# A change to a kernel

A Trainium2 kernel in Tile. Each change is traced through the code before it is run; then its result is given, and at the end why.

## The inputs

From the reference program:

~~~python
D_MODEL = 2048
BATCH = 1
SEQ = 256
DEPTH = 1
DEC_BATCH = 8
DEC_SEQ = 1
PAST_LEN = 2048
PAGE_SIZE = 128
N_MLSTM_HEADS = 4
MLSTM_DK = D_MODEL // 8
MLSTM_DV = D_MODEL // 4
MLSTM_QK = N_MLSTM_HEADS * MLSTM_DK
MLSTM_V = N_MLSTM_HEADS * MLSTM_DV
MLSTM_CHUNK = 64
HEAD_DIM = 64
N_Q_HEADS = D_MODEL // HEAD_DIM
N_KV_HEADS = 4
GROUP = N_Q_HEADS // N_KV_HEADS
ATT_Q = N_Q_HEADS * HEAD_DIM
ATT_KV = N_KV_HEADS * HEAD_DIM
WINDOW = 128
ROT_DIM = HEAD_DIM // 4
ROPE_THETA = 500000.0
D_FF = 11 * D_MODEL // 4
CONV_WIDTH = 3
EPS = 1e-6
D_IN = 2 * MLSTM_QK + 2 * MLSTM_V + 2 * N_MLSTM_HEADS + ATT_Q + 2 * ATT_KV + 2 * D_MODEL
kernel_name = "hybrid_mlstm_swa_sink_convffn_step"
_drawn_inputs = setup_inputs
def setup_inputs(seed: int = 0) -> dict:
    key = jax.random.key(seed)
    ks = jax.random.split(key, 24)
    f32 = jnp.float32
    L = DEPTH
    def nrm(k, shape, s):
        return jax.random.normal(k, shape, f32) * s
    return {
        "x_prompt": nrm(ks[0], (BATCH, SEQ, D_MODEL), 1.0),
        "x_sample": nrm(ks[1], (DEC_BATCH, DEC_SEQ, D_MODEL), 1.0),
        "state_mlstm_c": nrm(ks[2], (L, DEC_BATCH, N_MLSTM_HEADS, MLSTM_DV, MLSTM_DK), 0.1),
        "state_mlstm_n": nrm(ks[3], (L, DEC_BATCH, N_MLSTM_HEADS, MLSTM_DK), 0.1),
        "state_mlstm_m": nrm(ks[4], (L, DEC_BATCH, N_MLSTM_HEADS), 0.5),
        "cache_swa_k": nrm(ks[5], (L, DEC_BATCH, WINDOW, N_KV_HEADS, HEAD_DIM), 1.0),
        "cache_swa_v": nrm(ks[6], (L, DEC_BATCH, WINDOW, N_KV_HEADS, HEAD_DIM), 1.0),
        "state_ffn_conv": nrm(ks[7], (L, DEC_BATCH, CONV_WIDTH - 1, 2 * D_FF), 1.0),
        "g_pre_mix": 1.0 + nrm(ks[8], (L, D_MODEL), 0.05),
        "w_in": nrm(ks[9], (L, D_MODEL, D_IN), D_MODEL ** -0.5),
        "b_if": jnp.concatenate([-1.0 + nrm(ks[10], (L, N_MLSTM_HEADS), 0.1),
                                 3.0 + nrm(ks[11], (L, N_MLSTM_HEADS), 0.1)], axis=-1),
        "attn_sinks": nrm(ks[12], (L, N_Q_HEADS), 0.5),
        "w_branch_a": nrm(ks[13], (L, MLSTM_V, D_MODEL), MLSTM_V ** -0.5),
        "w_branch_b": nrm(ks[14], (L, ATT_Q, D_MODEL), ATT_Q ** -0.5),
        "w_out": nrm(ks[15], (L, D_MODEL, D_MODEL), D_MODEL ** -0.5),
        "g_post_mix": 1.0 + nrm(ks[16], (L, D_MODEL), 0.05),
        "g_pre_ffn": 1.0 + nrm(ks[17], (L, D_MODEL), 0.05),
        "w_up": nrm(ks[18], (L, D_MODEL, 2 * D_FF), D_MODEL ** -0.5),
        "w_conv": nrm(ks[19], (L, CONV_WIDTH, 2 * D_FF), CONV_WIDTH ** -0.5),
        "b_conv": nrm(ks[20], (L, 2 * D_FF), 0.02),
        "w_down": nrm(ks[21], (L, D_FF, D_MODEL), D_FF ** -0.5),
        "g_post_ffn": 1.0 + nrm(ks[22], (L, D_MODEL), 0.05),
    }
def setup_inputs(seed=0):
    import zlib
    import numpy as np
    out = dict(_drawn_inputs(seed))
    spreads = {}
    factors = {'attn_sinks': 4.85, 'b_conv': 3.44}
    for name, (base, spread) in spreads.items():
        noise = np.random.default_rng([zlib.crc32(name.encode()), seed]).standard_normal(out[name].shape)
        drawn = base * np.exp(spread * noise) if base else spread * noise
        out[name] = __import__('jax').numpy.asarray(drawn.astype(out[name].dtype))
    for name, factor in factors.items():
        out[name] = (out[name] * factor).astype(out[name].dtype)
    return out
~~~

## The kernel

This version passes the check below. Parts that the changes do not touch are left out, as marked.

~~~python
from contextlib import ExitStack
import numpy as np
import concourse.bacc as bacc
import concourse.bass as bass
import concourse.tile as tile
from concourse import mybir
from concourse.bass_utils import run_bass_kernel_spmd
F32 = mybir.dt.float32
F32R = mybir.dt.float32r
AF = mybir.ActivationFunctionType
ALU = mybir.AluOpType
AX = mybir.AxisListType
NOSYNC = mybir.DependencyInfo(mybir.DependencyClass.NoSync, mybir.DependencyReason.DATA)
PSUM = bass.MemoryType.PSUM
D = 2048
TP = 256
NB = 8
NT = TP + NB
KT = D // 128
DFF = 5632
FT = DFF // 128
EPS = 1e-6
PAST = 2048
NEG = -1.0e30
C_COS, C_SIN, C_MASK, C_UO, C_MGT, C_NEG3, C_SNK, C_SNKS, C_LEN = 0, 264, 528, 912, 1168, 1296, 1680, 1712, 1714
F_W, F_PAST, F_LEN = 0, 88 * 4, 88 * 4 + 88 * 16
def build(tc, a, o):
    nc = tc.nc
    V, S, G, T = nc.vector, nc.scalar, nc.gpsimd, nc.tensor
    with ExitStack() as ctx:
        wp = ctx.enter_context(tc.tile_pool(name="wp", bufs=3))
        up = ctx.enter_context(tc.tile_pool(name="up", bufs=28))
        cp = ctx.enter_context(tc.tile_pool(name="cp", bufs=6))
        kp = ctx.enter_context(tc.tile_pool(name="kp", bufs=1))
        tp = ctx.enter_context(tc.tile_pool(name="tp", bufs=2))
        pa = ctx.enter_context(tc.tile_pool(name="pa", bufs=4, space=PSUM))
        pm = ctx.enter_context(tc.tile_pool(name="pm", bufs=4, space=PSUM))
        dr = ctx.enter_context(tc.tile_pool(name="dr", bufs=1, space=bass.MemoryType.DRAM))
        def u(dt=F32, shape=(128, 4, NT), nm="u"):
            return up.tile(list(shape), dt, tag="u", name=nm)
        def cslot(shape, nm="cs"):
            return cp.tile(list(shape), F32, tag="c", name=nm)
        def bank(nm="m"):
            return pm.tile([128, 512], F32, tag="m", name=nm)
        def tmp(nm, shape=(128, NT), bufs=2, tag=None, dt=F32):
            return tp.tile(list(shape), dt, tag=tag or nm, name=nm, bufs=bufs)
        running, waiting = [], []
        clock = [0, 0]
        latest, chain, marks = [None, None, None], [], []
        def paced(ins, first):
            tc.add_manual_dep(ins.ins, first.ins.name, NOSYNC, reason="paced")
        def step():
            clock[0] += 1
            if waiting and clock[0] >= clock[1]:
                gen, gap = waiting.pop(0)
                clock[1] = clock[0] + gap
                running.append(gen)
            for gen in list(running):
                if next(gen, 1):
                    running.remove(gen)
        def launch(gen, gap=0):
            waiting.append((gen, gap))
        def drain():
            while running or waiting:
                clock[1] = 0
                step()
        def product(src, n, xh, xl, K, cuts=None, ahead=None, behind=()):
            ps = [pa.tile([128, 512], F32, tag="a", name="acc") for _ in range(n)]
            if cuts is None:
                cuts = list(range(0, K, 8 // n)) + [K]
            for k0, k1 in zip(cuts, cuts[1:]):
                kn = k1 - k0
                if ahead:
                    ahead(k0, k1)
                with tc.high_priority(0 if ahead else 4000):
                    raw = wp.tile([128, 8, 128], F32, tag="raw", name="raw")
                    wh = wp.tile([128, 8, 128], F32R, tag="wh", name="wh")
                    wl = wp.tile([128, 8, 128], F32R, tag="wl", name="wl")
                    m = n * kn
                    nc.sync.dma_start(out=raw[:, :m, :].rearrange("p (n k) c -> p n k c", n=n),
                                      in_=src[:, :, k0:k0 + kn, :].rearrange("n p k c -> p n k c"))
                    latest[0] = S.copy(out=wh[:, :m, :], in_=raw[:, :m, :])
                    latest[1] = V.tensor_sub(out=wl[:, :m, :], in0=raw[:, :m, :], in1=wh[:, :m, :].bitcast(F32))
                    if k0 == 4:
                        for w, b in zip(latest, behind):
                            paced(w, b)
                for i in range(n):
                    for k in range(kn):
                        kt, w = k0 + k, i * kn + k
                        h, l = xh[kt // 4][:, kt % 4, :], xl[kt // 4][:, kt % 4, :]
                        T.matmul(ps[i][:, :NT], wh[:, w, :], h, start=kt == 0, stop=False)
                        T.matmul(ps[i][:, :NT], wh[:, w, :], l, start=False, stop=False)
                        latest[2] = T.matmul(ps[i][:, :NT], wl[:, w, :], h, start=False, stop=kt == K - 1)
                marks.append(latest[2])
                if kn == 8:
                    step()
            return [p[:, :NT] for p in ps]
        def group(n, xh, xl, chunk):
            ps = [pa.tile([128, 512], F32, tag="a", name="acc") if i < 4 else bank("acc") for i in range(n)]
            for kt in range(KT):
                wh, wl = chunk(kt)
                h, l = xh[kt // 4][:, kt % 4, :], xl[kt // 4][:, kt % 4, :]
                for i in range(n):
                    T.matmul(ps[i][:, :NT], wh[:, i, :], h, start=kt == 0, stop=False)
                    T.matmul(ps[i][:, :NT], wh[:, i, :], l, start=False, stop=False)
                    latest[2] = T.matmul(ps[i][:, :NT], wl[:, i, :], h, start=False, stop=kt == KT - 1)
                marks.append(latest[2])
            return [p[:, :NT] for p in ps]
        def one(src, j, xh, xl, K=KT):
            return product(src[j:j + 1], 1, xh, xl, K)[0]
        def split(hi, lo, src):
            S.copy(out=hi, in_=src)
            V.tensor_sub(out=lo, in0=src, in1=hi.bitcast(F32))
        xh, xl = [u(F32R, nm="xh") for _ in range(4)], [u(F32R, nm="xl") for _ in range(4)]
        xr = [u(nm="xr") for _ in range(4)]
        gv = kp.tile([128, 4, 16], F32, name="gv")
        WT = a["w_in"]
        T_QM, T_KM, T_VM, T_OM, T_QA, T_KA, T_GA, T_GB = 0, 8, 16, 32, 48, 64, 68, 84
        onec = kp.tile([128, 1], F32, name="onec")
        V.memset(onec, 1.0)
        epsc = kp.tile([128, 1], F32, name="epsc")
# ... lines 122 to 126 left out
        for i in range(18):
            T.matmul(wb[:, :NT], warm[:, 0:128], warm, start=i == 0, stop=i == 17)
        def squares(ps, sq, k, n, after=None):
            for t, t0 in enumerate((0, 128, NT - 128)):
                mm = T.matmul(ps[:, t:t + 1], sq[:, t0:t0 + 128], onec, start=k == 0 and t == 0,
                              stop=k == n - 1 and t == 2, skip_group_check=True)
                if after:
                    paced(mm, after)
        pend = []
        xacc = u(shape=(128, 2, NT), nm="xacc")
        def flush_squares():
            for k0, k1 in pend:
                xc = xr[k0 // 4][:, k0 % 4:k0 % 4 + k1 - k0, :]
                if k1 <= 2:
                    S.activation(out=xacc[:, k0:k1, :], in_=xc, func=AF.Square)
                else:
                    sq = u(shape=(128, 2, NT), nm="sq")
                    S.activation(out=sq, in_=xc, func=AF.Square)
                    V.tensor_add(out=xacc, in0=xacc, in1=sq)
            pend.clear()
        def load_x(k0, k1):
            nc.sync.dma_start(out=xr[k0 // 4][:, k0 % 4:k0 % 4 + k1 - k0, :], in_=a["x"][:, k0:k1, :])
            if k0 == 0:
                nc.sync.dma_start(out=gv, in_=a["g"])
            for k in range(k0, k1):
                xk, gk = xr[k // 4][:, k % 4, :], gv[:, 0, k:k + 1]
                hi, lo = xh[k // 4][:, k % 4, :], xl[k // 4][:, k % 4, :]
                S.activation(out=hi, in_=xk, func=AF.Copy, scale=gk)
                V.scalar_tensor_tensor(out=lo, in0=xk, scalar=gk, in1=hi.bitcast(F32),
                                       op0=ALU.mult, op1=ALU.subtract)
            flush_squares()
            pend.append((k0, k1))
        psk = product(WT[T_KA:T_KA + 4], 4, xh, xl, KT, [0, 1, 2, 4, 6, 8, 10, 12, 14, 16], load_x)
        flush_squares()
        kc = kp.tile([128, 256], F32, name="kc")
        ident, ones = kc[:, 0:128], kc[:, 128:256]
        kt_ = kp.tile([128, C_LEN], F32, tag="kbig", name="katt")
        bif = kp.tile([4, 2], F32, name="bif")
        ms = kp.tile([8, 4], F32, name="ms")
        d8 = kp.tile([8, 8], F32, name="d8")
# ... lines 167 to 173 left out
        UO = kt_[:, C_UO:C_UO + 256]
        snk, snks = kt_[:, C_SNK:C_SNK + 32], kt_[:, C_SNKS:C_SNKS + 1]
        kr_ = kp.tile([128, 768], F32R, tag="sA", name="kr_")
        Mgt_r, NEG_r, id_r, ones_r = kr_[:, 0:128], kr_[:, 128:512], kr_[:, 512:640], kr_[:, 640:768]
        V.tensor_copy(out=kr_[:, 0:512], in_=kt_[:, C_MGT:C_MGT + 512])
        V.tensor_copy(out=kr_[:, 512:768], in_=kc)
        def rstd_from(sqs, nm, ahead=5000, after=()):
            with tc.high_priority(ahead):
                ps = bank("rs")
                for i, sq in enumerate(sqs):
                    squares(ps, sq, i, len(sqs), after[i] if i < len(after) else None)
                q = tmp("rq", (128, 16), tag="rq")
                r, w = q[:, 0:3], q[:, 3:6]
                first = S.activation(out=r, in_=ps[:, 0:3], func=AF.Sqrt, scale=1.0 / D, bias=epsc)
                V.reciprocal(out=r, in_=r)
                V.scalar_tensor_tensor(out=w, in0=r, scalar=-0.5 / D, in1=r, op0=ALU.mult, op1=ALU.mult)
                V.scalar_tensor_tensor(out=w, in0=ps[:, 0:3], scalar=D * EPS, in1=w, op0=ALU.add, op1=ALU.mult)
                chain[:] = [first, V.scalar_tensor_tensor(out=r, in0=w, scalar=1.5, in1=r, op0=ALU.add, op1=ALU.mult)]
                pb = bank("rb")[:, :NT]
                T.matmul(pb[:, 256:NT], r[:, 2:3].to_broadcast([128, 128]), ident[:, 120:128], start=True, stop=True)
                for t in range(2):
                    T.transpose(pb[:, 128 * t:128 * t + 128], r[:, t:t + 1].to_broadcast([128, 128]), ident)
                if not nm:
                    return pb
                sb = kp.tile([128, NT], F32, tag="rstd", name=nm)
                S.copy(out=sb, in_=pb)
                return sb
        def load_sqrt(src):
            S.activation(out=tmp("w1", (128, 1)), in_=src, func=AF.Sqrt)
        rstd = rstd_from([xacc[:, 0, :], xacc[:, 1, :]], "rstd")
        rot = list(range(8, 16)) + list(range(0, 8)) + list(range(16, 32))
        V.tensor_mul(out=cosT, in0=cosT, in1=rstd)
        V.tensor_mul(out=sinT, in0=sinT, in1=rstd)
        def rope(dst, src):
            kr, sh = tmp("kr", tag="t1"), tmp("sh", tag="t2")
            V.stream_shuffle(out=sh, in_=src, mask=rot)
            V.tensor_mul(out=kr, in0=src, in1=cosT)
            G.tensor_mul(out=sh, in0=sh, in1=sinT)
            G.tensor_add(out=dst, in0=kr, in1=sh)
        KZh, KZl = ([u(F32R, (128, 2, 2, 256), nm) for _ in range(2)] for nm in ("KZh", "KZl"))
        VHL = u(F32R, (128, 2, 4, 128), "VHL")
        kraw, kro = u(nm="kraw"), u(nm="kro")
        kvs = kp.tile([128, 4, NB], F32, name="kvs")
# ... lines 217 to 230 left out
        G.dma_start(out=o["k_new"], in_=kro[:, 0:2, 128:NT])
# ... lines 232 to 239 left out
        G.dma_start(out=o["v_new"], in_=kro[:, 2:4, 128:NT])
        V.tensor_copy(out=kvs, in_=kro[:, :, TP:NT])
# ... lines 242 to 245 left out
        def half(g, q4, Qh, Ql):
# ... lines 247 to 288 left out
            for sl in range(3):
                b = bank("pt")
                for hq in range(4):
                    src = P0[:, hq, :] if sl == 2 else P1[:, hq, 128 * sl:128 * sl + 128]
                    T.transpose(b[:, 128 * hq:128 * hq + 128], src, ident)
                t = u(F32R, (128, 2, 512), "PT")
# ... lines 295 to 401 left out
        ps = pa.tile([128, 512], F32, tag="a", name="acc")[:, :NT]
        for k0 in (0, 8):
            with tc.high_priority(4000):
                raw = wp.tile([128, 8, 128], F32, tag="raw", name="raw")
                wg = wp.tile([128, 8, 128], F32R, tag="wh", name="wh")
                nc.sync.dma_start(out=raw, in_=a["w_gate"][0, :, k0:k0 + 8, :])
                latest[0] = S.copy(out=wg, in_=raw)
                latest[1] = V.tensor_sub(out=wg[:, :, 64:128], in0=raw[:, :, 64:128], in1=wg[:, :, 64:128].bitcast(F32))
            for kt in range(k0, k0 + 8):
                for x, xs_ in enumerate((xh, xl)):
                    T.matmul(ps, wg[:, kt - k0, :], xs_[kt // 4][:, kt % 4, :], start=kt + x == 0, stop=kt + x == KT)
            step()
        gr, gt = u(nm="gr"), u(nm="gt")
        R_I, R_LF = gr[0:4, 0, :], gr[0:4, 1, :]
        t0, t1, t2, t3 = (gt[0:4, i, :] for i in range(4))
        rows = kp.tile([128, 4, 256], F32R, tag="sB", name="rows")
# ... lines 418 to 420 left out
        V.tensor_add(out=R_I, in0=ps[0:4, :], in1=t1)
        V.tensor_mul(out=R_I, in0=R_I, in1=rstd[0:4, :])
        V.tensor_scalar(out=R_I, in0=R_I, scalar1=bif[:, 0:1], scalar2=None, op0=ALU.add)
        V.tensor_add(out=t0, in0=ps[32:36, :], in1=t2)
        V.tensor_mul(out=t0, in0=t0, in1=rstd[0:4, :])
        gc = kp.tile([128, 4, 4], F32, name="gc")
        gch = kp.tile([128, 2, 4], F32R, name="gch")
        gcl = kp.tile([128, 2, 4], F32, name="gcl")
        sel = kp.tile([128, 4, 128], F32R, tag="sC", name="sel")
        for h in range(4):
            V.tensor_copy(out=sel[:, h, :], in_=ident[:, h:h + 1].to_broadcast([128, 128]))
        wd = kp.tile([128, 2, 4, 8], F32, name="wd")
        st = kp.tile([8, 4, 4], F32, name="st")
        mnew, wi, dc, em = (st[:, i, :] for i in range(4))
        def gates():
# ... lines 436 to 463 left out
            gs = kp.tile([8, 2, 4], F32, name="gs")
# ... lines 465 to 467 left out
            lfm = kp.tile([8, 4], F32, name="lfm")
# ... lines 469 to 475 left out
            dx = kp.tile([8, 2, 4, 8], F32, name="dx")
# ... lines 477 to 493 left out
        kqd = dr.tile([4, NB, 512], F32, name="kqd")
        ns = up.tile([8, 4, 256], F32, tag="u", name="ns")
        G.dma_start(out=ns, in_=a["n"])
        hmh, hml, wvs, finals = [], [], [], []
        hS = kp.tile([128, 16, NB], F32, name="hS")
        oS = kp.tile([128, 16, NB], F32, name="oS")
        rds = kp.tile([128, 4, NB], F32, name="rds")
        wv = kp.tile([128, 16, NB], F32, name="wv")
        def qk_products(hd):
            qk = u(nm="qk")
            for i in range(2):
                ps = one(WT, T_QM + 2 * hd + i, xh, xl)
                V.tensor_mul(out=qk[:, i, :], in0=ps, in1=rstd)
            for i in range(2):
                ps = one(WT, T_KM + 2 * hd + i, xh, xl)
                V.scalar_tensor_tensor(out=qk[:, 2 + i, :], in0=ps, scalar=0.0625, in1=rstd,
                                       op0=ALU.mult, op1=ALU.mult)
            return qk
        def decay(hd, qk, box):
            b = bank("kq8")
            for i in range(4):
                T.transpose(b[0:8, 128 * i:128 * i + 128], qk[:, i, TP:NT], ident)
            k8 = u(shape=(128, 1056), nm="k8")
            kq8, nj = k8[0:8, 0:512], k8[0:8, 512:768]
            V.tensor_copy(out=kq8, in_=b[0:8, :])
            G.dma_start(out=kqd[hd], in_=kq8)
            b = bank("ktk")
            for t in range(2):
                for i in range(2):
                    T.transpose(b[:, 256 * t + 128 * i:256 * t + 128 * i + 128],
                                qk[:, 2 + i, 128 * t:128 * t + 128], ident)
            ktk = u(shape=(128, 2, 256), nm="ktk")
            S.copy(out=ktk, in_=b.rearrange("p (t d) -> p t d", t=2))
            wk = u(F32R, (128, 1024), nm="wk")
            Bh, Bl = wk[:, 0:384], wk[:, 384:768]
            for dst, src in ((Bh, gch.bitcast(F32)), (Bl, gcl)):
                V.tensor_scalar(out=dst[:, 0:256], in0=UO, scalar1=src[:, 0, hd:hd + 1], scalar2=None, op0=ALU.mult)
                V.tensor_scalar(out=dst[:, 256:384], in0=UO[:, 0:128], scalar1=src[:, 1, hd:hd + 1], scalar2=None,
                                op0=ALU.mult)
            yield
            yield
            Gb, Sb = bank("G"), bank("S")
            T.matmul(Gb[:, 0:384], Mgt_r, Bh, start=True, stop=False)
            T.matmul(Gb[:, 0:384], Mgt_r, Bl, start=False, stop=False)
            T.matmul(Gb[:, 0:384], id_r, NEG_r, start=False, stop=False)
            T.matmul(Gb[:, 128:256], ones_r, Bh[:, 256:384], start=False, stop=False)
            T.matmul(Gb[:, 128:256], ones_r, Bl[:, 256:384], start=False, stop=False)
            for x in range(2):
                T.matmul(Gb[:, 0:256], sel[:, hd, :], rows[:, x, :], start=False, stop=False)
            for x in range(2):
                T.matmul(Gb[:, 256:384], sel[:, hd, :], rows[:, x, 128:256], start=False, stop=x == 1)
            for i in range(2):
                T.matmul(Sb[:, 0:256], qk[:, 2 + i, 0:128], qk[:, i, 0:256], start=i == 0, stop=i == 1)
            for i in range(2):
                T.matmul(Sb[:, 256:384], qk[:, 2 + i, 128:256], qk[:, i, 128:256], start=i == 0, stop=i == 1)
            W = u(shape=(128, 1024), nm="W")
            ST, rden = W[:, 384:768], W[:, 768:1024]
            S.activation(out=W[:, 0:256], in_=Gb[:, 0:256], func=AF.Exp, bias=gc[:, 0, hd:hd + 1])
            S.activation(out=W[:, 256:384], in_=Gb[:, 256:384], func=AF.Exp, bias=gc[:, 1, hd:hd + 1])
            V.tensor_mul(out=ST, in0=W[:, 0:384], in1=Sb[:, 0:384])
            Rh, Rl = u(F32R, (128, 896), "Rh"), u(F32R, (128, 896), "Rl")
            split(Rh[:, 0:256], Rl[:, 0:256], ST[:, 0:256])
            split(Rh[:, 512:640], Rl[:, 512:640], ST[:, 256:384])
            for t, (c0, wc) in enumerate(((256, 255), (640, 383))):
                hi, lo, wc = Rh[:, c0:c0 + 256], Rl[:, c0:c0 + 256], W[:, wc:wc + 1]
                S.activation(out=hi, in_=ktk[:, t, :], func=AF.Copy, scale=wc)
                V.scalar_tensor_tensor(out=lo, in0=ktk[:, t, :], scalar=wc, in1=hi.bitcast(F32),
                                       op0=ALU.mult, op1=ALU.subtract)
            nh = ns[:, hd, :]
            dn = tmp("dn", (8, 12))
            den, dd = dn[:, 0:1], dn[:, 4:12]
            V.tensor_scalar(out=nh, in0=nh, scalar1=dc[:, hd:hd + 1], scalar2=None, op0=ALU.mult)
            V.scalar_tensor_tensor(out=nh, in0=kq8[:, 256:512], scalar=wi[:, hd:hd + 1], in1=nh,
                                   op0=ALU.mult, op1=ALU.add)
            V.tensor_tensor_reduce(out=nj, in0=nh, in1=kq8[:, 0:256], scale=1.0, scalar=0.0, op0=ALU.mult,
                                   op1=ALU.add, accum_out=den)
            S.activation(out=den, in_=den, func=AF.Abs)
            V.tensor_max(out=den, in0=den, in1=em[:, hd:hd + 1])
            V.reciprocal(out=den, in_=den)
            V.tensor_scalar(out=dd, in0=d8, scalar1=den, scalar2=None, op0=ALU.mult)
            yield
            yield
            Db, nb = bank("den"), bank("n")
            for x, r in enumerate((Rh, Rl)):
                T.matmul(Db[:, 0:256], ones_r, r[:, 0:256], start=x == 0, stop=False)
                T.matmul(Db[:, 128:256], ones_r, r[:, 512:640], start=False, stop=x == 1)
            for x in range(2):
                T.matmul(Db[:, 256:512], sel[:, hd, :], rows[:, 2 + x, :], start=x == 0, stop=x == 1)
            for x, r in enumerate((Rh, Rl)):
                for c0 in (256, 640):
                    T.matmul(nb[:, 0:256], ones_r, r[:, c0:c0 + 256], start=x == 0 and c0 == 256,
                             stop=x == 1 and c0 == 640)
            T.matmul(nb[:, 256:264], ones[0:8, :], dd, start=True, stop=True)
            V.tensor_copy(out=rds[:, hd, :], in_=nb[:, 256:264])
            nf = k8[0:1, 768:1024]
            V.tensor_copy(out=nf, in_=nb[0:1, 0:256])
            G.dma_start(out=o["n_p"][hd:hd + 1, :], in_=nf)
            S.activation(out=rden, in_=Db[:, 0:256], func=AF.Abs)
            V.tensor_max(out=rden, in0=rden, in1=Db[:, 256:512])
            V.reciprocal(out=rden, in_=rden)
            box += [Rh, Rl, rden]
        def memory(hd, vT, box):
            vh, vl = u(F32R, (128, 2, 512), "vh"), u(F32R, (128, 2, 512), "vl")
            for t in range(2):
                b = bank("vtk")
                for i in range(4):
                    T.transpose(b[:, 128 * i:128 * i + 128], vT[:, i, 128 * t:128 * t + 128], ident)
                split(vh[:, t, :], vl[:, t, :], b)
            V.tensor_mul(out=wv[:, 4 * hd:4 * hd + 4, :], in0=vT[:, :, TP:NT],
                         in1=wd[:, 0, hd, :].unsqueeze(1).to_broadcast([128, 4, 8]))
            wvs.append(hd)
            yield
            while len(box) < 3:
                yield
            Rh, Rl, rden = box[:3]
            late = hd == 3
            h = u(shape=(128, 4, 256), nm="h")
            cf = None if late else u(shape=(128, 4, 256), nm="cf")
            yield
            terms = ((vh, Rh), (vh, Rl), (vl, Rh))
            for j in range(4):
                b = bank("nc")
                dv = slice(128 * j, 128 * j + 128)
                n = 256 if late else 512
                for x, (vv, r) in enumerate(terms):
                    T.matmul(b[:, 0:n], vv[:, 0, dv], r[:, 0:n], start=x == 0, stop=False)
                    T.matmul(b[:, 128:n], vv[:, 1, dv], r[:, 512:384 + n], start=False, stop=x == 2)
                V.tensor_mul(out=h[:, j, :], in0=b[:, 0:256], in1=rden)
                if not late:
                    S.copy(out=cf[:, j, :], in_=b[:, 256:512])
                yield
            def final():
                cf = u(shape=(128, 4, 256), nm="cf")
                for j in range(0, 4, 2):
                    b = bank("cf")
                    for i in range(2):
                        dv = slice(128 * (j + i), 128 * (j + i) + 128)
                        for x, (vv, r) in enumerate(terms):
                            for t, c0 in enumerate((256, 640)):
                                T.matmul(b[:, 256 * i:256 * i + 256], vv[:, t, dv], r[:, c0:c0 + 256],
                                         start=x + t == 0, stop=x + t == 3)
                    S.copy(out=cf[:, j:j + 2, :], in_=b.rearrange("p (i d) -> p i d", i=2))
                G.dma_start(out=o["c_p"][hd], in_=cf)
            if late:
                finals.append(final)
            else:
                G.dma_start(out=o["c_p"][hd], in_=cf)
            while len(box) < 4:
                yield
            so = box[3]
            V.tensor_mul(out=h, in0=h, in1=so[:, :, 0:TP])
            split(hmh[hd][:, :, 0:TP], hml[hd][:, :, 0:TP], h)
        nums = [kp.tile([128, 4, NB], F32, name=f"num{h}") for h in range(2)]
        def load_state(i):
            hd, bi = divmod(i, NB)
            if bi % 2 == 0:
                kb = cslot((128, 2, 512), "kb")
                G.dma_start(out=kb, in_=kqd[hd, bi:bi + 2, :].partition_broadcast(128))
                kbs.append(kb)
            Ct = cslot((128, 4, 256), "Ct")
            G.dma_start(out=Ct, in_=a["c"][hd, bi])
            cts.append(Ct)
        kbs, cts = [], []
        def states():
            for i in range(4 * NB):
                hd, bi = divmod(i, NB)
                num = nums[hd % 2]
                while len(wvs) <= hd:
                    yield
                if i == 0:
                    load_state(0)
                    for _ in range(3):
                        yield
                if i + 1 < 4 * NB:
                    while len(wvs) <= (i + 1) // NB:
                        yield
                    load_state(i + 1)
                kb, Ct = kbs[i // 2][:, bi % 2, :], cts[i]
                paced(S.activation(out=Ct, in_=Ct, func=AF.Copy, scale=wd[:, 1, hd, bi:bi + 1]), latest[0])
                for j in range(4):
                    V.scalar_tensor_tensor(out=Ct[:, j, :], in0=kb[:, 256:512], scalar=wv[:, 4 * hd + j, bi:bi + 1],
                                           in1=Ct[:, j, :], op0=ALU.mult, op1=ALU.add)
                    cj = tmp("cj", (128, 256), tag="t2")
                    V.tensor_tensor_reduce(out=cj, in0=Ct[:, j, :], in1=kb[:, 0:256], scale=1.0, scalar=0.0,
                                           op0=ALU.mult, op1=ALU.add, accum_out=num[:, j, bi:bi + 1])
                G.dma_start(out=o["c_s"][hd, bi], in_=Ct)
                if bi == NB - 1:
                    V.tensor_mul(out=hS[:, 4 * hd:4 * hd + 4, :], in0=num,
                                 in1=rds[:, hd, :].unsqueeze(1).to_broadcast([128, 4, 8]))
                for _ in range(3):
                    yield
            V.tensor_mul(out=hS, in0=hS, in1=oS)
            for hd in range(4):
                split(hmh[hd][:, :, TP:NT], hml[hd][:, :, TP:NT], hS[:, 4 * hd:4 * hd + 4, :])
        qk = qk_products(0)
        drain()
        for c in range(4):
            paced(S.activation(out=Bp[c], in_=Bp[c], func=AF.Sigmoid), latest[0])
        boxes = [[] for _ in range(4)]
        running.append(decay(0, qk, boxes[0]))
        for j in range(16):
            ps = one(a["wb"], j, hah, hal)
            V.tensor_mul(out=Bp[j // 4][:, j % 4, :], in0=ps, in1=Bp[j // 4][:, j % 4, :])
        running.append(states())
        for hd in range(4):
            if hd:
                qk = qk_products(hd)
                running.append(decay(hd, qk, boxes[hd]))
            vT = u(nm="vT")
            for i in range(4):
                ps = one(WT, T_VM + 4 * hd + i, xh, xl)
                V.tensor_mul(out=vT[:, i, :], in0=ps, in1=rstd)
            hmh.append(u(F32R, nm="hmh"))
            hml.append(u(F32R, nm="hml"))
            running.append(memory(hd, vT, boxes[hd]))
            so = u(nm="so")
            for i in range(4):
                ps = one(WT, T_OM + 4 * hd + i, xh, xl)
                V.tensor_mul(out=so[:, i, :], in0=ps, in1=rstd)
            S.activation(out=so, in_=so, func=AF.Sigmoid)
            V.tensor_copy(out=oS[:, 4 * hd:4 * hd + 4, :], in_=so[:, :, TP:NT])
            boxes[hd].append(so)
        ga = []
        for c in range(4):
            t = u(nm="ga")
            for i in range(4):
                ps = one(WT, T_GA + 4 * c + i, xh, xl)
                V.tensor_mul(out=t[:, i, :], in0=ps, in1=rstd)
            S.activation(out=t, in_=t, func=AF.Sigmoid)
            ga.append(t)
        drain()
        G.dma_start(out=o["n_s"], in_=ns)
        xs = []
        for c in range(4):
            t = cslot((128, 4, NT), "xs")
            G.dma_start(out=t, in_=a["x"][:, 4 * c:4 * c + 4, :])
            xs.append(t)
        fk = kp.tile([128, F_LEN], F32, tag="kbig", name="fk")
        G.dma_start(out=fk, in_=a["fk"])
        cw = fk[:, 0:352].rearrange("p (f w) -> p f w", w=4)
        past = fk[:, F_PAST:F_LEN].rearrange("p (f b w) -> p f b w", b=NB, w=2)
        pc = kp.tile([128, 88, NB], F32, tag="sA", name="pc")
        up_p = kp.tile([128, 88, 2], F32, tag="sC", name="up_p")
        pc2 = u(shape=(128, 88, NB), nm="pc2")
        G.tensor_mul(out=pc, in0=past[:, :, :, 0], in1=cw[:, :, 0:1].to_broadcast([128, 88, NB]))
        G.tensor_mul(out=pc2, in0=past[:, :, :, 1], in1=cw[:, :, 1:2].to_broadcast([128, 88, NB]))
        G.tensor_add(out=pc, in0=pc, in1=pc2)
        G.tensor_copy(out=past[:, :, :, 0], in_=past[:, :, :, 1])
        mxh, mxl = [], []
        for c in range(4):
            hi, lo = u(F32R, nm="mxh"), u(F32R, nm="mxl")
            for i in range(4):
                ps = one(a["wa"], 4 * c + i, hmh, hml)
                V.tensor_mul(out=ga[c][:, i, :], in0=ps, in1=ga[c][:, i, :])
                V.tensor_add(out=ga[c][:, i, :], in0=ga[c][:, i, :], in1=Bp[c][:, i, :])
                split(hi[:, i, :], lo[:, i, :], ga[c][:, i, :])
            mxh.append(hi)
            mxl.append(lo)
        def normed(w, K, xh, xl, gi, nm):
            acc = tmp("nacc", bufs=1)
            outs, last = [], []
            for j in range(16):
                if j % 4 == 0:
                    t = u(nm=nm)
                    outs.append(t)
                chunk = len(marks)
                ps = one(w, j, xh, xl, K)
                sq = acc if j == 0 else tmp("nsq", tag="t2", bufs=2)
                with tc.high_priority(5000 if j == 15 else 0):
                    S.activation(out=sq, in_=ps, func=AF.Square)
                if j == 12:
                    load_sqrt(sq[:, 0:1])
                S.activation(out=t[:, j % 4, :], in_=ps, func=AF.Copy, scale=gv[:, gi, j:j + 1])
                if j >= 14:
                    last.append(sq)
                elif j:
                    G.tensor_add(out=acc, in0=acc, in1=sq)
            for final in finals:
                final()
            finals.clear()
            return outs, rstd_from([acc] + last, None, after=[marks[chunk]] * 2)
        mog, r1 = normed(a["wo"], KT, mxh, mxl, 1, "mog")
        h2h, h2l = [u(F32R, nm="h2h") for _ in range(4)], [u(F32R, nm="h2l") for _ in range(4)]
        r1b = r1.unsqueeze(1).to_broadcast([128, 2, NT])
        with tc.high_priority(3000):
            for k0, k1 in ((0, 1), (1, 2), (2, 4), (4, 6), (6, 8), (8, 10), (10, 12), (12, 14), (14, 16)):
                m, x2 = (t[k0 // 4][:, k0 % 4:k0 % 4 + k1 - k0, :] for t in (mog, xs))
                V.tensor_mul(out=m, in0=m, in1=r1b[:, 0:k1 - k0, :])
                (V if k1 <= 4 else G).tensor_add(out=x2, in0=x2, in1=m)
                for k in range(k0, k1):
                    gk = gv[:, 2, k:k + 1]
                    xk, hi, lo = (t[k // 4][:, k % 4, :] for t in (xs, h2h, h2l))
                    S.activation(out=hi, in_=xk, func=AF.Copy, scale=gk)
                    V.scalar_tensor_tensor(out=lo, in0=xk, scalar=gk, in1=hi.bitcast(F32),
                                           op0=ALU.mult, op1=ALU.subtract)
        yh, yl = [], []
        Eb = kp.tile([128, 4, 2 + NT], F32, tag="sB", name="E")
        E = [Eb[:, i, :] for i in range(4)]
        V.memset(Eb[:, :, 0:2], 0.0)
        def conv(f, ps, e, nm):
            V.tensor_mul(out=e[:, 2:2 + NT], in0=ps, in1=r2)
            return conv2(f, e, nm)
        def conv2(f, e, nm):
            G.tensor_copy(out=up_p[:, f, :], in_=e[:, 256:258])
            G.tensor_copy(out=past[:, f, :, 1], in_=e[:, 258:266])
            c = tmp(nm, tag=nm)
            V.tensor_scalar(out=c, in0=e[:, 2:2 + NT], scalar1=cw[:, f, 2:3], scalar2=cw[:, f, 3:4],
                            op0=ALU.mult, op1=ALU.add)
            V.scalar_tensor_tensor(out=c[:, 0:TP], in0=e[:, 1:1 + TP], scalar=cw[:, f, 1:2], in1=c[:, 0:TP],
                                   op0=ALU.mult, op1=ALU.add)
            V.scalar_tensor_tensor(out=c[:, 0:TP], in0=e[:, 0:TP], scalar=cw[:, f, 0:1], in1=c[:, 0:TP],
                                   op0=ALU.mult, op1=ALU.add)
            V.tensor_add(out=c[:, TP:NT], in0=c[:, TP:NT], in1=pc[:, f, :])
            return c
        acc2, last2 = u(shape=(128, 2, NT), nm="acc2"), u(shape=(128, 2, NT), nm="last2")
        def squares2(c):
            x2 = xs[c // 2][:, 2 * (c % 2):2 * (c % 2) + 2, :]
            sq = acc2 if c == 0 else last2 if c == 7 else u(shape=(128, 2, NT), nm="sq2")
            ins = S.activation(out=sq, in_=x2, func=AF.Square)
            if 0 < c < 7:
                G.tensor_add(out=acc2, in0=acc2, in1=sq)
            return ins
        def up_chunk(k):
            with tc.high_priority(4000):
                raw = wp.tile([128, 8, 128], F32, tag="raw", name="raw")
                wh = wp.tile([128, 8, 128], F32R, tag="wh", name="wh")
                wl = wp.tile([128, 8, 128], F32R, tag="wl", name="wl")
                nc.sync.dma_start(out=raw[:, 0:6, :], in_=a["wu0"][:, k])
                latest[0] = S.copy(out=wh[:, 0:6, :], in_=raw[:, 0:6, :])
                latest[1] = V.tensor_sub(out=wl[:, 0:6, :], in0=raw[:, 0:6, :], in1=wh[:, 0:6, :].bitcast(F32))
            if k == 2:
                for w, b in zip(latest, chain):
                    paced(w, b)
            if k >= 5 and k % 2:
                paced(squares2((k - 5) // 2), latest[0])
            return wh, wl
        Es = [u(shape=(128, 1056), nm="E6") for _ in range(2)]
        E6 = [Es[i // 3][:, 266 * (i % 3):266 * (i % 3) + 266] for i in range(6)]
        for e in E6:
            V.memset(e[:, 0:2], 0.0)
        for e, ps in zip(E6, group(6, h2h, h2l, up_chunk)):
            S.copy(out=e[:, 2:2 + NT], in_=ps)
        for c in (6, 7):
            squares2(c)
        chunk = len(marks)
        seventh = one(a["wu"], 6, h2h, h2l)
        r2 = rstd_from([acc2[:, 0, :], acc2[:, 1, :], last2[:, 0, :], last2[:, 1, :]], "r2", 0, [marks[chunk]] * 4)
        def tile_of(f, j, e, nm):
            if j < 3:
                (G if f >= FT else V).tensor_mul(out=e[:, 2:2 + NT], in0=e[:, 2:2 + NT], in1=r2)
                return conv2(f, e, nm)
            return conv(f, seventh if j == 3 and f < FT else one(a["wu"], 2 * j + (f >= FT), h2h, h2l), e, nm)
        for j in range(FT):
            if j % 4 == 0:
                yh.append(u(F32R, nm="yh"))
                yl.append(u(F32R, nm="yl"))
            eg, ev = E6[2 * j:2 * j + 2] if j < 3 else E[2 * (j % 2):2 * (j % 2) + 2]
            cg = tile_of(j, j, eg, "t1")
            S.activation(out=cg, in_=cg, func=AF.Gelu_apprx_tanh)
            cv = tile_of(FT + j, j, ev, "t2")
            V.tensor_mul(out=cv, in0=cv, in1=cg)
            split(yh[-1][:, j % 4, :], yl[-1][:, j % 4, :], cv)
            if j % 22 == 21:
                for q in (0, FT):
                    fs = slice(q + j - 21, q + j + 1)
                    G.dma_start(out=o["conv_s"][:, fs], in_=past[:, fs])
        G.dma_start(out=o["conv_p"], in_=up_p)
        fo, r3 = normed(a["wdn"], FT, yh, yl, 3, "fog")
        r3b = r3.unsqueeze(1).to_broadcast([128, 2, NT])
        for c in range(8):
            k0 = 2 * (c % 2)
            f, x2 = fo[c // 2][:, k0:k0 + 2, :], xs[c // 2][:, k0:k0 + 2, :]
            V.tensor_mul(out=f, in0=f, in1=r3b)
            (G if c in (0, 2, 4, 5, 6) else V).tensor_add(out=f, in0=f, in1=x2)
            nc.sync.dma_start(out=o["y"][:, 2 * c:2 * c + 2, :], in_=f)
def tiles(w):
    k, n = w.shape
    return np.ascontiguousarray(w.reshape(k // 128, 128, n // 128, 128).transpose(2, 1, 0, 3))
def fold(v):
    return np.ascontiguousarray(v.reshape(v.shape[:-1] + (v.shape[-1] // 128, 128)))
def host_inputs(i):
    f = np.float32
    x = np.concatenate([i["x_prompt"][0], i["x_sample"][:, 0]], 0)
    w = i["w_in"][0]
    A = {}
    A["x"] = np.ascontiguousarray(x.T.reshape(16, 128, NT).transpose(1, 0, 2))
    A["w_in"] = np.concatenate([tiles(w[:, :6144]), tiles(w[:, 6152:])], 0)
    wg = np.zeros((D, 128), f)
    wg[:, 0:4] = w[:, 6144:6148]
    wg[:, 32:36] = w[:, 6148:6152]
    wg[:, 64:128] = wg[:, 0:64]
    A["w_gate"] = tiles(wg)
    A["wa"], A["wb"], A["wo"] = (tiles(i[n][0]) for n in ("w_branch_a", "w_branch_b", "w_out"))
    wu = tiles(i["w_up"][0])
    A["wu"] = wu.reshape(2, FT, 128, 16, 128).transpose(1, 0, 2, 3, 4).reshape(88, 128, 16, 128)
    A["wu0"] = np.ascontiguousarray(A["wu"][0:6].transpose(1, 2, 0, 3))
    A["wdn"] = tiles(i["w_down"][0])
    g = np.stack([i[n][0] for n in ("g_pre_mix", "g_post_mix", "g_pre_ffn", "g_post_ffn")])
    A["g"] = np.ascontiguousarray(g.reshape(4, 16, 128).transpose(2, 0, 1))
    A["bif"] = np.ascontiguousarray(i["b_if"][0].reshape(2, 4).T)
    A["n"] = np.ascontiguousarray(i["state_mlstm_n"][0])
    A["m"] = np.ascontiguousarray(i["state_mlstm_m"][0])
    A["d8"] = np.eye(8, dtype=f)
    c = i["state_mlstm_c"][0]
    A["c"] = np.ascontiguousarray(c.reshape(NB, 4, 4, 128, 256).transpose(1, 0, 3, 2, 4))
    k, v = i["cache_swa_k"][0], i["cache_swa_v"][0]
    A["kT"] = np.ascontiguousarray(k.reshape(NB, 128, 2, 128).transpose(3, 0, 2, 1))
    A["vc"] = np.ascontiguousarray(v.reshape(NB, 128, 2, 128).transpose(1, 0, 2, 3))
    r = np.arange(128)
    A["kc"] = np.concatenate([np.eye(128, dtype=f), np.ones((128, 128), f)], 1)
    pos = np.concatenate([np.arange(TP), np.full(NB, PAST)]).astype(f)
    inv = (f(500000.0) ** (-np.arange(8, dtype=f) * f(2.0) / f(16))).astype(f)
    ang = pos[None, :] * inv[:, None]
    cos = np.ones((64, NT), f)
    sin = np.zeros((64, NT), f)
    cos[0:8] = cos[8:16] = np.cos(ang)
    sin[0:8], sin[8:16] = -np.sin(ang), np.sin(ang)
    z, n = f(0), f(NEG)
    mask = np.concatenate([np.where(r[None] >= r[:, None], z, n), np.where(r[None] <= r[:, None], z, n),
                           np.where(r[None] <= r[:, None], z, n)], 1)
    U = (r[:, None] <= r[None]).astype(f)
    Mgt = (r[:, None] > r[None]).astype(f)
    negt = np.where(r[:, None] > r[None], n, z)
    sk = i["attn_sinks"][0]
    katt = np.concatenate([np.tile(cos, (2, 1)), np.tile(sin, (2, 1)), mask, U, np.ones((128, 128), f), Mgt, negt,
                           np.zeros((128, 128), f), negt,
                           np.tile(sk[None], (128, 1)), np.tile(sk, 4)[:, None], np.zeros((128, 1), f)], 1)
    A["katt"] = np.ascontiguousarray(katt, dtype=f)
    cw = np.concatenate([i["w_conv"][0], i["b_conv"]], 0).reshape(4, 88, 128).transpose(2, 1, 0)
    past = i["state_ffn_conv"][0].reshape(NB, 2, 88, 128).transpose(3, 2, 0, 1)
    A["fk"] = np.concatenate([cw.reshape(128, -1), past.reshape(128, -1)], 1)
    return {q: np.ascontiguousarray(t) for q, t in A.items()}
OUTS = {"y": (128, 16, NT), "c_p": (4, 128, 4, 256), "n_p": (4, 256), "m_p": (4, 1),
        "k_new": (128, 2, 136), "v_new": (128, 2, 136), "conv_p": (128, 88, 2),
        "c_s": (4, NB, 128, 4, 256), "n_s": (8, 4, 256), "m_s": (8, 4),
        "k_s": (128, NB, 2, 128), "v_sh": (127, NB, 2, 128), "conv_s": (128, 88, NB, 2)}
def host_outputs(r):
    y = r["y"].transpose(1, 0, 2).reshape(D, NT).T
    yp, ys = y[None, :TP], y[TP:, None]
    cpr = r["c_p"].transpose(0, 2, 1, 3).reshape(1, 1, 4, 512, 256)
    npr = r["n_p"].reshape(1, 1, 4, 256)
    mpr = r["m_p"].reshape(1, 1, 4)
    out = []
    for n in ("k", "v"):
        t = r[n + "_new"].transpose(1, 0, 2).reshape(256, 136).T
        if n == "k":
            smp = r["k_s"].transpose(1, 3, 2, 0)
        else:
            smp = np.concatenate([r["v_sh"].reshape(127, NB, 256), t[None, 128:]], 0).transpose(1, 0, 2)
        out.append((t[:128].reshape(1, 1, 128, 4, 64), smp.reshape(1, NB, 128, 4, 64)))
# ... lines 944 to 948 left out
    cvs = r["conv_s"].transpose(2, 3, 1, 0).reshape(1, NB, 2, 2 * DFF)
    return tuple(np.ascontiguousarray(t) for t in (yp, ys, cpr, npr, mpr, kpr, vpr, cvp, cs, nsm, msm, ks, vs, cvs))
def kernel(**inputs):
    arrays = host_inputs({k: np.asarray(v) for k, v in inputs.items()})
    nc = bacc.Bacc("TRN2", target_bir_lowering=False, num_devices=1)
    a = {k: nc.dram_tensor("in_" + k, v.shape, mybir.dt.from_np(v.dtype), kind="ExternalInput").ap()
         for k, v in arrays.items()}
    o = {k: nc.dram_tensor("out_" + k, s, F32, kind="ExternalOutput").ap() for k, s in OUTS.items()}
    with tile.TileContext(nc) as tc:
        build(tc, a, o)
    r = run_bass_kernel_spmd(nc, [{"in_" + k: v for k, v in arrays.items()}], core_ids=[0])
    return host_outputs({k: r.results[0]["out_" + k] for k in OUTS})
~~~

## The check

Each version is built for the chip and then run in the instruction-level simulator with its race detector on. The run must end, and the outputs must be finite and agree with the reference within bounds. A version can fail by a data race, a semaphore race, a deadlock, NaN or inf, wrong values, a read of memory that it has not written, or a refusal by the build. The simulator fills memory that was never written with NaN and refuses most reads of bytes that still belong to an earlier tile. Tile gives a tile its slot at its first write; tiles of one tag take their slots in the order in which the code first writes them, while other ready work may be reordered; a deadlock over slots is found when the kernel is built.

## Change 1, to the kernel above

~~~diff
--- before.py
+++ after.py
@@ -606,7 +606,7 @@
             while len(box) < 3:
                 yield
             Rh, Rl, rden = box[:3]
-            late = hd == 3
+            late = hd >= 1
             h = u(shape=(128, 4, 256), nm="h")
             cf = None if late else u(shape=(128, 4, 256), nm="cf")
             yield
~~~

### Trace

1. The diff has one hunk, in `memory`: `late = hd == 3` becomes `late = hd >= 1`. For heads 1 and 2, `cf` is no longer made inside the generator, `n` falls from 512 to 256, the `S.copy` into `cf` is skipped, and `final` goes into `finals` instead of the immediate `c_p` DMA. Touched: tag "u" (28 slots), the `pm` banks "nc" and "cf" (4 slots), and the lifetimes of `vh`, `vl`, `Rh`, `Rl`.

2. Are the narrower matmuls still correct? With n = 256, `r[:, 0:n]` is 256 columns, and `r[:, 512:384 + n]` is 512:640, 128 columns, matching `b[:, 128:256]`. `start` is on x == 0 and `stop` on the last matmul. `h` reads `b[:, 0:256]`, all of it written. Head 3 already had these shapes; here they follow from the arithmetic for every late head.

3. Do the closures bind per head? `final` uses `terms` and `hd`, locals of each generator call, and makes its own `cf`. Each head therefore writes its own `o["c_p"][hd]`. In `final`, each half bank has `start=x + t == 0` on its own 256 columns. The second half's start clears the bank's bits only after the first half's six matmuls are done, so the Trainium skill's PSUM rule on a second `first_mm` does no harm. Values are sound.

4. How long do the operands live now? `for final in finals` runs in `normed`, after the sixteen `wo` products. Before the change, heads 1 and 2 finished with `vh`, `vl`, `Rh`, `Rl` in their j loop. Now each head keeps four "u" slots until its final matmuls: eight more slots, from heads 1 and 2, still held when head 3 runs.

5. Count "u" while `decay(3)` runs. `xh` and `xl` hold 8, needed by the head 3 `T_VM` and `T_OM` products and the sixteen `T_GA` products. `hmh` and `hml` of heads 0, 1, 2 hold 6, needed by the `wa` products. `ns` holds 1, still used by `nh = ns[:, hd, :]`. The retained terms of heads 1 and 2 hold 8. Subtotal 23.

6. `Bp` is created in the left-out lines, so its pool is not certain. It is unlikely to share `cp`: four `xs` tiles are loaded there before the `wa` loop reads `Bp`, and 4 + 4 exceeds 6 slots, so two of those loads would have to wait. Tag "u" is likely, giving 27. The count is also worth making without it.

7. Head 3 then first-writes, in order, `qk`, `k8`, `ktk`, `wk`, `vT` and, after two yields, `W`, `Rh`, `Rl`. With `Bp` in "u", `qk` takes slot 28 and `k8` finds none. Without `Bp`, `qk` and `wk` can be released once the G and S matmuls end. `k8` stays (`nf`, `kq8`), `ktk` feeds the second parts of `Rh` and `Rl`, `vT` waits for `vtk`, and `W` holds `ST`. Then 23 + `k8`, `ktk`, `vT`, `W`, `Rh`, `Rl` = 29, over 28 as well.

8. Could the deferred finals be scheduled early and free the eight slots? Their matmuls depend only on old tiles and a bank. But bank "cf" is tag "m", first written in code order after head 3's `G`, `S`, `vtk`, `den`, `n` and "nc" banks. `G` needs `Bh` in `wk`, a later "u" tile than `k8`; `den` needs `Rh` and `Rl`. With `Bp` counted, `k8` blocks `wk`, hence `G`, hence every "cf" bank. In the other count, `Rl` blocks only the later matmuls of `den`, whose first write reads `Rh` alone, so it is not certain that the same banks are blocked. The finals' own `cf` is also a later "u" tile.

9. Could another holder leave early? The last readers of `xh` and `xl` are the `ga` products. They need "a" banks, of which there are four, each emptied into a later "u" tile (`vT`, `so`, `ga`), so they stall. `hmh` is read by `wa`, which needs `hmh[3]`, later still. The `n_s` DMA of `ns` depends on head 3's own update, whose `nj` and `kq8` sit in `k8`. Nothing breaks the cycle.

10. Was the old version inside the limit? At the step 7 point it lacks the eight: 29 − 8 = 21, or 25 with `Bp`. The difference is exactly the retained operands.

11. Weighing: arithmetic, indices and accumulation hold, so no wrong value or race is in view. The "u" slots run out in head 3: a first write waits for a slot whose release lies behind that write. That cycle would be found at the build. The remaining doubt is the unseen home of `Bp` and the exact interleaving; the forecast is a deadlock.

Verdict before the run: it deadlocks (chance of passing: 7 in 100).

### Result

The version deadlocked.

~~~text
DeadlockException: Deadlock detected!
Tile E_12005 (needed by I-12006, InstMemset from kernel.py::792) is waiting for a slot of tag 'sB' of pool 'kp' (bufs=1); all of that tag's slots are held by rows_2069.
Tile fk_9737 (needed by I-9738, InstDMACopy from kernel.py::732) is waiting for a slot of tag 'kbig' of pool 'kp' (bufs=1); all of that tag's slots are held by katt_435.
Tile k8_7939 (needed by I-7940, InstTensorCopy from kernel.py::518) is waiting for a slot of tag 'u' of pool 'up' (bufs=28); all of that tag's slots are held by Bp_2088, Bp_2429, Bp_2838, Bp_3208, Rh_6001, Rh_7018, Rl_6002, Rl_7019, hmh_5219, hmh_6227, hmh_7244, hml_5220, hml_6228, hml_7245, ns_3554, qk_7600, vh_6261, vh_7278, vl_6262, vl_7279, xh_78, xh_79, xh_80, xh_81, xl_82, xl_83, xl_84, xl_85.
Tile acc_8264 (needed by I-8271, InstMatmult from kernel.py::91) is waiting for a slot of tag 'a' of pool 'pa' (bufs=4); all of that tag's slots are held by acc_7887, acc_7985, acc_8102, acc_8183.
Tile wh_8403 (needed by I-8406, InstTensorCopy from kernel.py::82) is waiting for a slot of tag 'wh' (without tag= or offset=, a tile's tag is its name) of pool 'wp' (bufs=3); all of that tag's slots are held by wh_8266, wh_8313, wh_8365.
Tile raw_8536 (needed by I-8539, InstDMACopy from kernel.py::80) is waiting for a slot of tag 'raw' (without tag= or offset=, a tile's tag is its name) of pool 'wp' (bufs=3); all of that tag's slots are held by raw_8402, raw_8442, raw_8496.
If the tiles on a line above must be live at the same time, raise bufs= for their tag or give some of them another tag.
  line 957, in kernel: with tile.TileContext(nc) as tc:
~~~

## Why change 1 failed

Another version passed the same check. Against the failing version:

~~~diff
--- before.py
+++ after.py
@@ -606,7 +606,7 @@
             while len(box) < 3:
                 yield
             Rh, Rl, rden = box[:3]
-            late = hd >= 1
+            late = hd == 3
             h = u(shape=(128, 4, 256), nm="h")
             cf = None if late else u(shape=(128, 4, 256), nm="cf")
             yield
@@ -764,22 +764,24 @@
                 if j == 12:
                     load_sqrt(sq[:, 0:1])
                 S.activation(out=t[:, j % 4, :], in_=ps, func=AF.Copy, scale=gv[:, gi, j:j + 1])
-                if j >= 14:
+                if j == 15:
                     last.append(sq)
                 elif j:
                     G.tensor_add(out=acc, in0=acc, in1=sq)
             for final in finals:
                 final()
             finals.clear()
-            return outs, rstd_from([acc] + last, None, after=[marks[chunk]] * 2)
+            return outs, rstd_from([acc] + last, None, after=[marks[chunk + (K // 8 - 1) // 2]])
         mog, r1 = normed(a["wo"], KT, mxh, mxl, 1, "mog")
         h2h, h2l = [u(F32R, nm="h2h") for _ in range(4)], [u(F32R, nm="h2l") for _ in range(4)]
         r1b = r1.unsqueeze(1).to_broadcast([128, 2, NT])
         with tc.high_priority(3000):
             for k0, k1 in ((0, 1), (1, 2), (2, 4), (4, 6), (6, 8), (8, 10), (10, 12), (12, 14), (14, 16)):
                 m, x2 = (t[k0 // 4][:, k0 % 4:k0 % 4 + k1 - k0, :] for t in (mog, xs))
-                V.tensor_mul(out=m, in0=m, in1=r1b[:, 0:k1 - k0, :])
-                (V if k1 <= 4 else G).tensor_add(out=x2, in0=x2, in1=m)
+                scaled = V.tensor_mul(out=m, in0=m, in1=r1b[:, 0:k1 - k0, :])
+                if k0 == 1:
+                    paced(scaled, added)
+                added = (V if k1 <= 4 else G).tensor_add(out=x2, in0=x2, in1=m)
                 for k in range(k0, k1):
                     gk = gv[:, 2, k:k + 1]
                     xk, hi, lo = (t[k // 4][:, k % 4, :] for t in (xs, h2h, h2l))
@@ -835,9 +837,13 @@
             S.copy(out=e[:, 2:2 + NT], in_=ps)
         for c in (6, 7):
             squares2(c)
+        with tc.high_priority(5000):
+            V.tensor_add(out=last2[:, 0, :], in0=last2[:, 0, :], in1=last2[:, 1, :])
+            V.tensor_add(out=acc2[:, 0, :], in0=acc2[:, 0, :], in1=acc2[:, 1, :])
+            V.tensor_add(out=acc2[:, 0, :], in0=acc2[:, 0, :], in1=last2[:, 0, :])
         chunk = len(marks)
         seventh = one(a["wu"], 6, h2h, h2l)
-        r2 = rstd_from([acc2[:, 0, :], acc2[:, 1, :], last2[:, 0, :], last2[:, 1, :]], "r2", 0, [marks[chunk]] * 4)
+        r2 = rstd_from([acc2[:, 0, :]], "r2", 5000, [marks[chunk]])
         def tile_of(f, j, e, nm):
             if j < 3:
                 (G if f >= FT else V).tensor_mul(out=e[:, 2:2 + NT], in0=e[:, 2:2 + NT], in1=r2)
~~~

The fault is `late = hd >= 1`. For heads 1 and 2 it appends `final` to `finals`. `final` still reads `vh`, `vl`, `Rh` and `Rl`, and it is traced only in `normed`, after the sixteen `wo` products. Each of those heads therefore keeps four slots of tag "u" while head 3 is built.

The message's holders add up to the limit: xh 4, xl 4, Bp 4, hmh 3, hml 3, ns 1, Rh 2, Rl 2, vh 2, vl 2, qk 1, total 28. `k8_7939`, head 3's, finds no slot.

The eight retained tiles are freed only by the finals' matmuls. Those write "m" banks that come after head 3's `G` and `den` banks in first-write order. `G` needs `wk`, a "u" tile later than `k8`, so the wait closes on itself. The waits on `fk`, `E`, `acc`, `wh` and `raw` are likely consequences.

The deciding rule, slots given in first-write order, is stated with the check, and the message shows the stuck slot. In the passing kernel the same lines are protected by `hd == 3`: heads 0 to 2 fill `cf` inside the j loop and release their operands, and `k8` for head 3 precedes the only deferred operands.

Hunk 1 restores that condition and cures the cause.

On a chip. The build stops while the instructions are being ordered, so no program exists and nothing reaches a chip.

The trace in hindsight. Steps 4 to 8 decided it: eight retained slots on top of the long-lived 15 give 23, and `Bp` makes 27. `qk` then takes the last slot and `k8` finds none, as the message prints. 

Step 6 rested on a left-out line, the pool of `Bp`; the message settles it by listing four `Bp` tiles under tag 'u'. That makes the count without `Bp` in step 7, 29 over 28, unneeded and not run. Step 8's branch through `Rl` is likewise not run. The soundness of values and accumulation found in steps 2 and 3 was never reached by a run of this version.

To carry over. When a change defers work past a later tile's first write, count every operand the deferred closure still reads against `bufs` of its tag, and check whether the deferred instructions need slots or banks that come after the blocked tile in first-write order.
